# Down-projection seven-product scheme: partial sums kept in PSUM banks across products, with a new order for the last two products and new banks for the closing norm

A Trainium2 kernel in Tile, reviewed for correctness before it was run.

## The reference

~~~python
import math
import jax, jax.numpy as jnp
from jax import lax
import numpy as np
D_MODEL = 1024
BATCH = 1
SEQ = 1024
DEPTH = 1
DEC_BATCH = 8
DEC_SEQ = 8
PAST_LEN = 8192
PAGE_SIZE = 128
S5_WIDTH = D_MODEL // 2
S5_GROUP = 16
S5_GROUPS = S5_WIDTH // S5_GROUP
S5_STATE = 64
CM_WIDTH = D_MODEL - S5_WIDTH
CM_HEADS = 8
CM_HEAD_DIM = CM_WIDTH // CM_HEADS
CHUNK = 128
IN_WIDTH = S5_WIDTH + 2 * CM_WIDTH
MIX_WIDTH = S5_WIDTH + CM_WIDTH
D_FF = -(-8 * D_MODEL // (3 * 256)) * 256
EPS = 1e-6
DT_MIN = 1e-3
DT_MAX = 1e-1
kernel_name = "hymba_s5_chunkgmlp_decoder_step"
def rmsnorm(x, g):
    xf = x.astype(jnp.float32)
    r = lax.rsqrt(jnp.mean(xf * xf, axis=-1, keepdims=True) + EPS)
    return (xf * r * g.astype(jnp.float32)).astype(x.dtype)
def layernorm(x, g, b):
    xf = x.astype(jnp.float32)
    mu = jnp.mean(xf, axis=-1, keepdims=True)
    xc = xf - mu
    r = lax.rsqrt(jnp.mean(xc * xc, axis=-1, keepdims=True) + EPS)
    return (xc * r * g.astype(jnp.float32) + b.astype(jnp.float32)).astype(x.dtype)
def _complex_affine_combine(e1, e2):
    a1r, a1i, b1r, b1i = e1
    a2r, a2i, b2r, b2i = e2
    ar = a2r * a1r - a2i * a1i
    ai = a2r * a1i + a2i * a1r
    br = a2r * b1r - a2i * b1i + b2r
    bi = a2r * b1i + a2i * b1r + b2i
    return (ar, ai, br, bi)
def s5_mixer(xs, h0_re, h0_im, lam_re, lam_im, log_dt, b_re, b_im, c_re, c_im,
             d_skip, w_glu, b_glu):
    f32 = jnp.float32
    Bn, T, _ = xs.shape
    xf = xs.astype(f32)
    u = xf.reshape(Bn, T, S5_GROUPS, S5_GROUP)
    dt = jnp.exp(log_dt.astype(f32))[:, None]
    lr = lam_re.astype(f32)
    li = lam_im.astype(f32)
    mag = jnp.exp(lr * dt)
    ar = mag * jnp.cos(li * dt)
    ai = mag * jnp.sin(li * dt)
    den = lr * lr + li * li
    qr = ((ar - 1.0) * lr + ai * li) / den
    qi = (ai * lr - (ar - 1.0) * li) / den
    br_, bi_ = b_re.astype(f32), b_im.astype(f32)
    bbr = qr[..., None] * br_ - qi[..., None] * bi_
    bbi = qr[..., None] * bi_ + qi[..., None] * br_
    bu_r = jnp.einsum('btgi,gni->btgn', u, bbr)
    bu_i = jnp.einsum('btgi,gni->btgn', u, bbi)
    h0r = h0_re.astype(f32)
    h0i = h0_im.astype(f32)
    bu_r = bu_r.at[:, 0].add(ar * h0r - ai * h0i)
    bu_i = bu_i.at[:, 0].add(ar * h0i + ai * h0r)
    a_r = jnp.broadcast_to(ar, bu_r.shape)
    a_i = jnp.broadcast_to(ai, bu_i.shape)
    _, _, hr, hi = lax.associative_scan(_complex_affine_combine, (a_r, a_i, bu_r, bu_i), axis=1)
    y = (jnp.einsum('btgn,gon->btgo', hr, c_re.astype(f32))
         - jnp.einsum('btgn,gon->btgo', hi, c_im.astype(f32)))
    y = y.reshape(Bn, T, S5_WIDTH) + d_skip.astype(f32) * xf
    g = jax.nn.gelu(y)
    out = g * jax.nn.sigmoid(g @ w_glu.astype(f32) + b_glu.astype(f32))
    return out.astype(xs.dtype), hr[:, -1], hi[:, -1]
def chunk_mixer(uv, ln_g, ln_b, w_s, b_s):
    Bn, T, _ = uv.shape
    uv = jax.nn.gelu(uv)
    u = uv[..., :CM_WIDTH]
    v = layernorm(uv[..., CM_WIDTH:], ln_g, ln_b)
    Lc = T if T < CHUNK else CHUNK
    n_chunks = -(-T // Lc)
    Tp = n_chunks * Lc
    vp = jnp.pad(v, ((0, 0), (0, Tp - T), (0, 0)))
    vc = vp.reshape(Bn, n_chunks, Lc, CM_HEADS, CM_HEAD_DIM)
    mask = jnp.tril(jnp.ones((Lc, Lc), dtype=bool))
    w = jnp.where(mask[None], w_s[:, :Lc, :Lc], jnp.zeros((), w_s.dtype))
    mixed = jnp.einsum('hts,bcshd->bcthd', w, vc)
    mixed = mixed + jnp.transpose(b_s[:, :Lc])[None, None, :, :, None]
    mixed = mixed.reshape(Bn, Tp, CM_WIDTH)[:, :T]
    out = u * mixed
    start = ((T - 1) // CHUNK) * CHUNK
    return out, v[:, start:]
def swiglu(x, w_gate, w_up, w_down):
    return (jax.nn.silu(x @ w_gate) * (x @ w_up)) @ w_down
def setup_inputs(seed: int = 0) -> dict:
    key = jax.random.key(seed)
    ks = jax.random.split(key, 32)
    f32 = jnp.float32
    nrm = lambda k, shape, s: jax.random.normal(k, shape, f32) * s
    x_prompt = nrm(ks[0], (BATCH, SEQ, D_MODEL), 1.0)
    x_sample = nrm(ks[1], (DEC_BATCH, DEC_SEQ, D_MODEL), 1.0)
    state_s5_re = nrm(ks[2], (DEPTH, DEC_BATCH, S5_GROUPS, S5_STATE), 0.1)
    state_s5_im = nrm(ks[3], (DEPTH, DEC_BATCH, S5_GROUPS, S5_STATE), 0.1)
    norm1 = 1.0 + nrm(ks[4], (DEPTH, D_MODEL), 0.02)
    w_in = nrm(ks[5], (DEPTH, D_MODEL, IN_WIDTH), D_MODEL ** -0.5)
    lam_re = -0.5 * jnp.exp(nrm(ks[6], (DEPTH, S5_GROUPS, S5_STATE), 0.05))
    lam_im = jnp.broadcast_to(math.pi * jnp.arange(S5_STATE, dtype=f32),
                              (DEPTH, S5_GROUPS, S5_STATE)) + nrm(ks[7], (DEPTH, S5_GROUPS, S5_STATE), 0.01)
    log_dt = jax.random.uniform(ks[8], (DEPTH, S5_GROUPS), f32,
                                math.log(DT_MIN), math.log(DT_MAX))
    b_re = nrm(ks[9], (DEPTH, S5_GROUPS, S5_STATE, S5_GROUP), (2 * S5_GROUP) ** -0.5)
    b_im = nrm(ks[10], (DEPTH, S5_GROUPS, S5_STATE, S5_GROUP), (2 * S5_GROUP) ** -0.5)
    c_re = nrm(ks[11], (DEPTH, S5_GROUPS, S5_GROUP, S5_STATE), (2 * S5_STATE) ** -0.5)
    c_im = nrm(ks[12], (DEPTH, S5_GROUPS, S5_GROUP, S5_STATE), (2 * S5_STATE) ** -0.5)
    d_skip = nrm(ks[13], (DEPTH, S5_WIDTH), 1.0)
    w_glu = nrm(ks[14], (DEPTH, S5_WIDTH, S5_WIDTH), S5_WIDTH ** -0.5)
    b_glu = nrm(ks[15], (DEPTH, S5_WIDTH), 0.01)
    cm_ln_g = 1.0 + nrm(ks[16], (DEPTH, CM_WIDTH), 0.02)
    cm_ln_b = nrm(ks[17], (DEPTH, CM_WIDTH), 0.01)
    w_s = nrm(ks[18], (DEPTH, CM_HEADS, CHUNK, CHUNK), CHUNK ** -0.5)
    b_s = 1.0 + nrm(ks[19], (DEPTH, CM_HEADS, CHUNK), 0.01)
    g_s5 = 1.0 + nrm(ks[20], (DEPTH, S5_WIDTH), 0.02)
    g_cm = 1.0 + nrm(ks[21], (DEPTH, CM_WIDTH), 0.02)
    w_out = nrm(ks[22], (DEPTH, MIX_WIDTH, D_MODEL), MIX_WIDTH ** -0.5)
    norm2 = 1.0 + nrm(ks[23], (DEPTH, D_MODEL), 0.02)
    w_gate = nrm(ks[24], (DEPTH, D_MODEL, D_FF), D_MODEL ** -0.5)
    w_up = nrm(ks[25], (DEPTH, D_MODEL, D_FF), D_MODEL ** -0.5)
    w_down = nrm(ks[26], (DEPTH, D_FF, D_MODEL), D_FF ** -0.5)
    norm_f = 1.0 + nrm(ks[27], (D_MODEL,), 0.02)
    return {"x_prompt": x_prompt, "x_sample": x_sample,
            "state_s5_re": state_s5_re, "state_s5_im": state_s5_im,
            "norm1": norm1, "w_in": w_in, "lam_re": lam_re, "lam_im": lam_im,
            "log_dt": log_dt, "b_re": b_re, "b_im": b_im, "c_re": c_re, "c_im": c_im,
            "d_skip": d_skip, "w_glu": w_glu, "b_glu": b_glu,
            "cm_ln_g": cm_ln_g, "cm_ln_b": cm_ln_b, "w_s": w_s, "b_s": b_s,
            "g_s5": g_s5, "g_cm": g_cm, "w_out": w_out, "norm2": norm2,
            "w_gate": w_gate, "w_up": w_up, "w_down": w_down, "norm_f": norm_f}
def reference(x_prompt, x_sample, state_s5_re, state_s5_im, norm1, w_in, lam_re, lam_im,
              log_dt, b_re, b_im, c_re, c_im, d_skip, w_glu, b_glu, cm_ln_g, cm_ln_b,
              w_s, b_s, g_s5, g_cm, w_out, norm2, w_gate, w_up, w_down, norm_f):
    def layer(x, h0r, h0i, l):
        h = rmsnorm(x, norm1[l])
        p = h @ w_in[l]
        o_s5, hr, hi = s5_mixer(p[..., :S5_WIDTH], h0r, h0i, lam_re[l], lam_im[l], log_dt[l],
                                b_re[l], b_im[l], c_re[l], c_im[l], d_skip[l], w_glu[l], b_glu[l])
        o_cm, v_rows = chunk_mixer(p[..., S5_WIDTH:], cm_ln_g[l], cm_ln_b[l], w_s[l], b_s[l])
        mix = jnp.concatenate([rmsnorm(o_s5, g_s5[l]), rmsnorm(o_cm, g_cm[l])], axis=-1)
        x = x + mix @ w_out[l]
        x = x + swiglu(rmsnorm(x, norm2[l]), w_gate[l], w_up[l], w_down[l])
        return x, hr, hi, v_rows
    xp, xs = x_prompt, x_sample
    zeros_state = jnp.zeros((BATCH, S5_GROUPS, S5_STATE), jnp.float32)
    pr, pi_, pv, sr, si, sv = [], [], [], [], [], []
    for l in range(DEPTH):
        xp, hr, hi, vr = layer(xp, zeros_state, zeros_state, l)
        pr.append(hr); pi_.append(hi); pv.append(vr)
        xs, hr, hi, vr = layer(xs, state_s5_re[l], state_s5_im[l], l)
        sr.append(hr); si.append(hi); sv.append(vr)
    y_prompt = rmsnorm(xp, norm_f)
    y_sample = rmsnorm(xs, norm_f)
    return (y_prompt, y_sample, jnp.stack(pr), jnp.stack(pi_), jnp.stack(pv),
            jnp.stack(sr), jnp.stack(si), jnp.stack(sv))
_first_inputs = setup_inputs
def setup_inputs(seed=0):
    import zlib
    import numpy as np
    out = dict(_first_inputs(seed))
    spreads = {}
    factors = {'b_glu': 8.0,
     'cm_ln_g': 2.814,
     'cm_ln_b': 5.943,
     'b_s': 8.0,
     'g_s5': 5.256,
     'g_cm': 5.515,
     'norm2': 5.178,
     'norm_f': 3.095}
    for name, (base, spread) in spreads.items():
        noise = np.random.default_rng([zlib.crc32(name.encode()), seed]).standard_normal(out[name].shape)
        drawn = base * np.exp(spread * noise) if base else spread * noise
        out[name] = __import__('jax').numpy.asarray(drawn.astype(out[name].dtype))
    for name, factor in factors.items():
        out[name] = (out[name] * factor).astype(out[name].dtype)
    return out
_narrow_inputs = setup_inputs
def setup_inputs(seed=0):
    out = dict(_narrow_inputs(seed))
    wider = {'cm_ln_g': 3.17, 'cm_ln_b': 3.17, 'b_s': 6.17, 'g_s5': 3.38, 'g_cm': 3.37, 'norm_f': 3.5}
    for name, times in wider.items():
        mean = out[name].mean()
        out[name] = (mean + times * (out[name] - mean)).astype(out[name].dtype)
    return out
_drawn_inputs = setup_inputs
def setup_inputs(seed=0):
    import zlib
    import numpy as np
    out = dict(_drawn_inputs(seed))
    spreads = {}
    factors = {}
    for name, (base, spread) in spreads.items():
        noise = np.random.default_rng([zlib.crc32(name.encode()), seed]).standard_normal(out[name].shape)
        drawn = base * np.exp(spread * noise) if base else spread * noise
        out[name] = __import__('jax').numpy.asarray(drawn.astype(out[name].dtype))
    for name, factor in factors.items():
        out[name] = (out[name] * factor).astype(out[name].dtype)
    return out
~~~

## The kernel before

This version passed the check below.

Parts that the change does not touch are left out, as marked.

~~~python
import math
from contextlib import ExitStack
import numpy as np
import concourse.bass as bass
import concourse.tile as tile
from concourse import mybir
from concourse._compat import with_exitstack
F32 = mybir.dt.float32
F32R = mybir.dt.float32r
I32 = mybir.dt.int32
AF = mybir.ActivationFunctionType
ALU = mybir.AluOpType
PSUM = bass.MemoryType.PSUM
DRAM = bass.MemoryType.DRAM
D = 1024
NT = 1088
W = 512
NG = 32
NF = 22
CH = ((0, 384), (384, 384), (768, 320))
NH = 272
LAG = ((7, 4), (140, 3), (226, 2), (238, 3))
AHEAD = 4
EPS = 1e-6
FD = 2
XR = 6
U3 = 1
WG = 4, 5
WP = 2, 5
RG = 1, 2
GA = 1, 3
SQP = 3
SP = (1, 1, 3)
XP = (1, 1, 13)
E32 = float(np.float32(math.e))
ECOR = (math.e - E32) / E32
TWO_PI = 2.0 * math.pi
# ... lines 38 to 40 left out
MAGIC = 12582912.0
# ... lines 42 to 48 left out
SIN_C, COS_C = _sin_coef()
GP = {"norm1": (0, 8), "norm2": (8, 16), "normf": (16, 24), "gs5": (24, 28), "bglu": (28, 32),
      "gcm": (32, 36), "sgn": (36, 37), "nsgn": (37, 38), "lng": (38, 42), "lnb": (42, 46)}
class Arena:
    def __init__(self, name, a, tags):
        self.name, self.a, self.tags, self.n = name, a, tags, {}
    def tile(self, shape, dt, tag, name=None, bufs=None):
        off, size, cnt = self.tags[tag]
        i = self.n.get(tag, 0)
        self.n[tag] = i + 1
        n = int(np.prod(shape[1:]))
        off += (i % cnt) * size
        t = self.a[:, off:off + n]
        assert dt == self.a.dtype
        if len(shape) == 3:
            t = t.rearrange("p (a b) -> p a b", a=shape[1])
        return t
@with_exitstack
def layer_kernel(ctx: ExitStack, tc: tile.TileContext, A, O, dbg=None):
    nc = tc.nc
    V, S, P, PE, Q = nc.vector, nc.scalar, nc.gpsimd, nc.tensor, nc.sync
    def pool(name, side="left", bufs=1, space=None):
        kw = {"space": space} if space is not None else {"side": side, "reuse_waits": "tile"}
        st = ExitStack()
        return st.enter_context(tc.tile_pool(name=name, bufs=bufs, **kw)), st
    cst, _c = pool("cst")
    actp, _a = pool("act")
    rawp, _r = pool("raw")
    ctx.enter_context(_c)
    ctx.enter_context(_a)
    ctx.enter_context(_r)
    ps, _p = pool("ps", bufs=8, space=PSUM)
    ctx.enter_context(_p)
    dram, _d = pool("dr", space=DRAM)
    ctx.enter_context(_d)
    BANKS = {"mm": 4, "s5": 3, "sp": 1}
    def bank(name="b", tag="mm"):
        return ps.tile([128, 512], F32, tag=tag, name=name, bufs=BANKS[tag])
    xh = actp.tile([128, 8, NT], F32R, name="xh")
    xl = actp.tile([128, 8, NT], F32R, name="xl")
    gp = cst.tile([128, 46], F32, name="gp")
    idn = cst.tile([128, 128], F32, name="idn")
    ones = cst.tile([128, 128], F32, name="ones")
    epsc = cst.tile([128, 1], F32, name="epsc")
    warm = cst.tile([128, 1], F32, name="warm")
    us_d = dram.tile([4, 8, 16, 8, 136], F32, name="us_d")
    ys_d = dram.tile([4, 8, 16, 8, 136], F32, name="ys_d")
    def fmaj(d, m):
        return d[m].rearrange("t i g c -> (i g) t c")
    def tc2n(a, n0, n):
        return a[:, :, n0 // 8:(n0 + n) // 8].rearrange("p t c -> p c t")
    def nat(a):
        return a.rearrange("p (c t) -> p c t", t=8)
    def gcol(n, i):
        a = GP[n][0] + i
        return gp[:, a:a + 1]
    def raw(name, shape):
        n = int(np.prod(shape))
        t = rawp.tile([128, 1024], F32, tag="raw", name=name, bufs=3)[:, :n]
        if len(shape) == 2:
            t = t.rearrange("p (a b) -> p a b", a=shape[0])
        return t
    def split(src, hi, lo, eng=None):
        S.activation(hi, src, AF.Copy)
        return (eng or V).tensor_tensor(lo, src, hi.bitcast(F32), ALU.subtract)
    def mm3(p, wh, wl, ah, al, start, stop):
        PE.matmul(p, wh, ah, start=start, stop=False)
        PE.matmul(p, wh, al, start=False, stop=False)
        return PE.matmul(p, wl, ah, start=False, stop=stop)
    SQB = {"cw": 1, "prep": SQP}
    def tmp_sq(pl, n, name):
        return pl.tile([128, 384], F32, tag="sq", name=name, bufs=SQB.get(pl.name, 2))[:, :n]
    LAST = {}
    def sum_sq(sq, n, p=None, first=True, last=True):
        p = bank("ss", "sp")[:, :n] if p is None else p
        LAST["sum"] = PE.matmul(p, ones, sq, start=first, stop=last)
        return p
    def rsqrt_bc(pl, p, n, scale):
        a = pl.tile([128, NH], F32, "rsa") if isinstance(pl, Arena) and "rsa" in pl.tags else tmp_sq(pl, n, "rsa")
        y = pl.tile([128, 384], F32, tag="rsy", name="rsy")[:, :n]
        LAST["rsqrt"] = S.activation(y, p, AF.Abs_reciprocal_sqrt, scale=scale, bias=epsc)
        V.scalar_tensor_tensor(a, p, EPS / scale, y, op0=ALU.add, op1=ALU.mult)
        V.scalar_tensor_tensor(a, a, -0.5 * scale, y, op0=ALU.mult, op1=ALU.mult)
        V.scalar_tensor_tensor(y, a, 1.5, y, op0=ALU.add, op1=ALU.mult)
        return y
    def accum_sq(pl, acc, src, first):
        if first:
            S.activation(acc, src, AF.Square)
            return
        sq = tmp_sq(pl, int(np.prod(src.shape[1:])), "sq")
        if len(src.shape) == 3:
            sq = nat(sq)
        S.activation(sq, src, AF.Square)
        V.tensor_tensor(acc, acc, sq, ALU.add)
    lncp, lnc_st = pool("lnc", side="right")
    prep, prep_st = pool("prep", side="right")
    cwt, cw_st = pool("cw")
    cwr = cwt.tile([128, 6528], F32R, name="cwr")
    cwf = cwt.tile([128, 1536], F32, name="cwf")
    wqp = Arena("wq", cwr, {"wqh": (0, 1024, 3), "wql": (3072, 1024, 3)})
    cwp = Arena("cw", cwf, {"ur": (0, 384, 2), "sq": (768, 384, 1), "rsy": (1152, 384, 1)})
    s5p, s5_st = pool("s5")
    rB = lncp.tile([128, NT], F32, name="rB")
    r1c = lncp.tile([128, 9], F32, name="r1c")
    sqs = prep.tile([128, 384], F32, name="sqs")
    mhalf = lncp.tile([128, 16], F32, name="mhalf")
    V.memset(ones, 1.0)
# ... lines 156 to 158 left out
    s5i = prep.tile([128, 3, NG], F32, name="s5i")
    Q.dma_start(s5i, A["s5i"])
    Q.dma_start(gp, A["gp"])
    def pt(name, shape):
        return prep.tile([128] + list(shape), F32, tag=name, name=name)
    LR, LI, LD = s5i[:, 0, :], s5i[:, 1, :], s5i[:, 2, :]
# ... lines 165 to 176 left out
    WQ = {}
    def load_q(key, src, to=None):
        r = raw(f"w{key[0]}{key[1]}{key[2]}", (4, 256))
        Q.dma_start(r, src)
        h, l = to or [wqp.tile([128, 4, 256], F32R, tag=x, name=x) for x in ("wqh", "wql")]
# ... lines 182 to 189 left out
    GATE = {}
    def load_x(c, k2):
        n0, n = CH[c]
        r = prep.tile([128, 2, 384], F32, tag="xr", name="xr", bufs=XR)[:, :, 0:n]
        Q.dma_start(r, A["xT"][:, 2 * k2:2 * k2 + 2, n0:n0 + n])
        for i in range(2):
            k = 2 * k2 + i
            hs = xh[:, k, n0:n0 + n]
            S.activation(hs, r[:, i, :], AF.Copy, scale=gcol("norm1", k))
            GATE[c, k] = V.scalar_tensor_tensor(xl[:, k, n0:n0 + n], r[:, i, :], gcol("norm1", k), hs.bitcast(F32),
                                                op0=ALU.mult, op1=ALU.subtract)
            if c:
                accum_sq(prep, sqs[:, :n], r[:, i, :], k == 0)
            else:
                sq = tmp_sq(prep, n, "sq")
                S.activation(sq, r[:, i, :], AF.Square)
                N1["p"] = sum_sq(sq, n, N1.get("p"), k == 0, k == 7)
    N1 = {}
    def norm1_bc(c):
        n0, n = CH[c]
        y = rsqrt_bc(prep, sum_sq(sqs[:, :n], n) if c else N1["p"], n, 1.0 / D)
        V.tensor_copy(rB[:, n0:n0 + n], y)
    MM = {}
    def fm_group(q, c, tag="mm"):
        n0, n = CH[c]
        pp = [bank(f"pu{m}", tag)[:, :n] for m in range(2)]
        km = [(k, m) for k in range(8) for m in range(2)]
        for k, m in km if q == 0 else sorted(km, key=lambda x: x[1]):
            wh, wl = wq(q, k, slice(128 * m, 128 * m + 128))
            MM[q, c] = mm3(pp[m], wh, wl, xh[:, k, n0:n0 + n], xl[:, k, n0:n0 + n], k == 0, k == 7)
        return pp
    US = {}
    def s5_in(q, c):
        n0, n = CH[c]
        pp = fm_group(q, c, "s5" if c == 2 else "mm")
        for m in range(2):
            mt = 2 * q + m
            if c == 0:
                US[mt] = prep.tile([128, 8, 136], F32, tag="us", name="us", bufs=2)
# ... lines 229 to 248 left out
    h0 = s5p.tile([128, NG, 8], F32, name="h0")
    h0s = prep.tile([128, NG, 8], F32, name="h0s")
# ... lines 251 to 253 left out
    with tc.issue_after(GATE[GA].ins):
# ... lines 255 to 259 left out
        V.tensor_scalar(th[:, 8:10, :], th[:, 0:2, :], 256.0, None, op0=ALU.mult)
        kk, zz, sn, co = pt("kk", [10, NG]), pt("zz", [10, NG]), pt("sn", [10, NG]), pt("co", [10, NG])
        V.tensor_scalar(kk, th, 1.0 / TWO_PI, MAGIC, op0=ALU.mult, op1=ALU.add)
        V.tensor_scalar(kk, kk, -MAGIC, None, op0=ALU.add)
        for r in (RC1, RC2, RC3):
            V.scalar_tensor_tensor(th, kk, -r, th, op0=ALU.mult, op1=ALU.add)
        V.tensor_scalar(th, th, 0.5, None, op0=ALU.mult)
        V.tensor_tensor(zz, th, th, ALU.mult)
# ... lines 268 to 274 left out
        V.scalar_tensor_tensor(co, co, 1.0, sn, op0=ALU.add, op1=ALU.mult)
        V.scalar_tensor_tensor(kk, sn, -2.0, sn, op0=ALU.mult, op1=ALU.mult)
        V.tensor_scalar(sn, co, 2.0, None, op0=ALU.mult)
        V.tensor_scalar(co, kk, 1.0, None, op0=ALU.add)
        pc = s5p.tile([128, 9, NG], F32, name="pc")
        psn = s5p.tile([128, 9, NG], F32, name="psn")
# ... lines 281 to 295 left out
        mag8 = s5p.tile([128, NG], F32, name="mag8")
# ... lines 297 to 313 left out
        wr = s5p.tile([128, 8, NG], F32, name="wr")
        ws = s5p.tile([128, 8, NG], F32, name="ws")
# ... lines 316 to 330 left out
        fs = s5p.tile([128, NG, 9], F32, name="fs")
# ... lines 332 to 338 left out
        dsk = s5p.tile([16, NG], F32, name="dsk")
        Q.dma_start(dsk, A["dskip"])
        V.tensor_scalar(sn[:, 3:10, :], sn[:, 3:10, :], nsgn, None, op0=ALU.mult)
        e64 = s5p.tile([128, 2, NG], F32, name="e64")
# ... lines 343 to 345 left out
        for nm, lv, j0 in (("b", 3, 3), ("a", 3, 6)):
            n = 1 << lv
            tcn = s5p.tile([128, NG, n], F32, name=f"tc{nm}")
            tsn = s5p.tile([128, NG, n], F32, name=f"ts{nm}")
# ... lines 350 to 366 left out
    v = vup.tile([128, 9, W], F32, name="v")
    s5w, s5w_st = pool("s5w")
    mbs = [s5w.tile([128, 4, 8, 16], F32, name=f"mb{i}") for i in range(2)]
# ... lines 370 to 373 left out
    BUFS = {"U": 2, "bc": 2, "T": 2, "Q": 2, "S": 2, "W": 2, "C": 2, "I": 2, "H": 2}
    def wt(tag, name, shape):
        n = int(np.prod(shape))
        t = s5w.tile([128, n], F32, tag=tag, name=name, bufs=BUFS.get(tag, 1))
        if len(shape) == 2:
            return t.rearrange("p (a b) -> p a b", a=shape[0])
        return t.rearrange("p (a b c) -> p a b c", a=shape[0], b=shape[1])
    S5 = [{} for _ in range(8)]
    def s5_a(pi):
        g0 = 4 * pi
        gs = slice(g0, g0 + 4)
        U = S5[pi]["U"] = wt("U", "U", (4, 136))
# ... lines 386 to 401 left out
        QKf = QK.rearrange("p g t i -> p g (t i)")
        pb = bank("ptr", "s5")
        for g in range(4):
            PE.transpose(pb[:, 128 * g:128 * g + 128], PTf[:, g, :], idn)
        Pg = wt("G", "Pg", (4, 128))
        S.activation(Pg.rearrange("p g i -> p (g i)"), pb, AF.Copy)
        Ss = wt("S", "Ss", (4, 136))
        for h in range(2):
            sb = bank("sb", "s5")
            for g in range(2):
                PE.matmul(sb[:, 136 * g:136 * g + 136], Pg[:, 2 * h + g, :], U[:, 2 * h + g, :], start=True, stop=True)
            S.activation(Ss[:, 2 * h:2 * h + 2, :].rearrange("p g c -> p (g c)"), sb[:, 0:272], AF.Copy)
        V.tensor_tensor(fs[:, gs, 1:9], fs[:, gs, 1:9], Ss[:, :, 128:136], ALU.add)
        Sw = wt("W", "Sw", (4, 128))
        Q.dma_start(Sw[0:64], Ss[64:128, :, 0:128])
        swap = Q.dma_start(Sw[64:128], Ss[0:64, :, 0:128])
        kb = bank("kb", "s5")
        for g in range(4):
            PE.matmul(kb[0:16, 128 * g:128 * g + 128], PTf[:, g, 112:128], QKf[:, g, 0:128], start=True, stop=True)
        mb = mbs[pi % 2]
        S.activation(mb[0:16], kb[0:16, :].rearrange("p (g t i) -> p g t i", g=4, t=8), AF.Copy)
        dk = s5w.tile([16, 4, 16], F32, tag="dk", name="dk")
        V.tensor_tensor(dk, idn[0:16, 0:16].unsqueeze(1).to_broadcast([16, 4, 16]),
# ... lines 425 to 428 left out
        CO, SI = wt("C", "CO", (4, 128)), wt("I", "SI", (4, 128))
# ... lines 430 to 442 left out
        for i, x in enumerate((CO, SI)):
            S.activation(x[:, :, 0:63], x[:, :, 126:63:-1], AF.Copy, scale=(1.0, -1.0)[i])
            S.activation(x[:, :, 127:128], e64[:, i, gs].unsqueeze(2), AF.Copy)
        S5[pi].update(QKf=QKf, Ss=Ss, Sw=Sw, CO=CO, SI=SI)
    def s5_b(pi):
# ... lines 448 to 464 left out
    def s5_c(pi):
# ... lines 466 to 476 left out
        for h in range(2):
            yb = bank("yb", "s5")
            for g in range(2):
                o = yb[:, 136 * g:136 * g + 136]
                PE.matmul(o, mbf[:, 2 * h + g, :], U[:, 2 * h + g, :], start=True, stop=False)
                PE.matmul(o, QKf[:, 2 * h + g, 16:144], Hp[:, 2 * h + g, :], start=False, stop=True)
            S.activation(ys[:, 2 * h:2 * h + 2, :].rearrange("p g c -> p (g c)"), yb[:, 0:272],
                         AF.Gelu_apprx_tanh)
# ... lines 485 to 491 left out
    Q.dma_start(O["fs"], fs)
    if dbg and dbg.get("stop") == "s5":
        for st in (s5w_st, s5_st, cw_st, vu_st, lnc_st):
            st.close()
        return
    lgb = lncp.tile([128, 2 * W + 64], F32, tag="L", name="lgb")
    lng, lnb = lgb[:, 0:W], lgb[:, W:2 * W]
    bB = lncp.tile([128, 4, 128], F32, name="bB")
    bd = lncp.tile([128, 8, 64], F32, name="bd")
    mk = rawp.tile([128, 1024], I32, tag="raw", name="mk", bufs=3)[:, 0:192]
# ... lines 502 to 515 left out
    sqo = lncp.tile([128, NT], F32, tag="L", name="sqo")
    wT = lncp.tile([128, 8, 128], F32, name="wT")
# ... lines 518 to 521 left out
    for q in range(2):
        p = bank("rsw", "sp")
        with tc.issue_after(MM[RG].ins):
            PE.matmul(p, ones, wT[:, 4 * q:4 * q + 4, :].rearrange("p h t -> p (h t)"), start=True, stop=True)
        for i in range(4):
            m, h = divmod(4 * q + i, 2)
# ... lines 528 to 530 left out
    st = lncp.tile([128, 9, 6], F32, name="st")
    mv = lncp.tile([128, 9, 2], F32, name="mv")
    def v_quarter(q, j):
        p = bank("pv")
        for k in range(8):
            wh, wl = wq(q, k, slice(0, 256))
            mm3(p[:, 0:256], xh[:, k, tok(j)], xl[:, k, tok(j)], wh, wl, k == 0, k == 7)
        S.activation(v[:, j, 256 * (q - 2):256 * (q - 1)], p[:, 0:256], AF.Gelu_apprx_tanh, scale=r1c[:, j:j + 1])
    def ln(j):
# ... lines 540 to 549 left out
    def cm_out(q, c):
        n0, n = CH[c]
        pp = fm_group(q, c)
        for i in range(2):
            m = 2 * (q - 4) + i
            ur = cwp.tile([128, 384], F32, tag="ur", name="ur", bufs=2)[:, :n]
            V.tensor_tensor(ur, pp[i], rB[:, n0:n0 + n], ALU.mult)
            S.activation(ur, ur, AF.Gelu_apprx_tanh)
            p = bank("spt", "s5" if (q, c) > (5, 1) else "sp")[:, :n]
            for x in range(0, n, 128):
                j = (n0 + x) // 128
                r0, w = (0, wT) if j < 8 else (64, bd)
                for h in range(2):
                    PE.matmul(p[64 * h:64 * h + 64, x:x + 128 - r0], v[r0:128, j, 128 * m + 64 * h:128 * m + 64 * h + 64],
                              w[r0:128, 2 * m + h, :], start=True, stop=True)
            for om, o, w in om_blocks(m, c):
                d = [x[:, o:o + w] for x in (p, ur, sqo[:, n0:n0 + n])]
# ... lines 567 to 597 left out
    def cm_mix(c):
        n0, n = CH[c]
        rb = rsqrt_bc(cwp, sum_sq(sqo[:, n0:n0 + n], n), n, 1.0 / W)
        for m in range(4):
            for om, o, w in om_blocks(m, c):
# ... lines 603 to 614 left out
    fb = fbp.tile([128, 3072], F32R, name="fb")
    fbt = fbp.tile([128, 2 * NH], F32, name="fbt")
    WO = [(cwr[:, 1024 * i:1024 * i + 1024], cwr[:, 3072 + 1024 * i:4096 + 1024 * i]) for i in range(3)]
# ... lines 618 to 622 left out
    wgh = gl.tile([128, 4, W], F32R, name="wgh")
    wgl = gl.tile([128, 4, W], F32R, name="wgl")
# ... lines 625 to 629 left out
    for m in range(4):
        g5 = gl.tile([128, 8, 136], F32, name=f"g5{m}")
# ... lines 632 to 638 left out
    def glu(c):
        n0, n = CH[c]
        acc = ACC5[c] = gl.tile([128, 384], F32, tag="acc", name="acc", bufs=3)[:, :n]
        for m in range(4):
            p = bank("pg", "s5" if m % 2 else "mm")
            for k in range(4):
                mm3(p[:, :n], wgh[:, k, 128 * m:128 * m + 128], wgl[:, k, 128 * m:128 * m + 128],
                    xh[:, k, n0:n0 + n], xl[:, k, n0:n0 + n], k == 0, k == 3)
            sg = gl.tile([128, 384], F32, tag="sg", name="sg", bufs=2)[:, :n]
# ... lines 648 to 651 left out
    def glu_mix(c):
        n0, n = CH[c]
        rb = rsqrt_bc(gl, sum_sq(ACC5[c], n), n, 1.0 / W)
        for m in range(4):
            scaled_split(tc2n(G5[m], n0, n), gcol("gs5", m), nat(rb), nat(xh[:, m, n0:n0 + n]),
# ... lines 657 to 669 left out
    x1a = x1p.tile([128, 2, NT], F32, name="x1a")
# ... lines 671 to 674 left out
    for k, n in enumerate((7, 4, 2, 4, 7)):
        t = x1q.tile([128, n, NH], F32, tag=f"q{k}", name=f"x1q{k}")
        for j in range(n):
            X1B[divmod(i + j, 6)] = t[:, j, :]
        for c in range(i // 6, (i + n - 1) // 6 + 1):
            a, b = max(i, 6 * c), min(i + n, 6 * c + 6)
            X1RUN.setdefault(c, []).append((t[:, a - i:b - i, :], a - 6 * c, b - 6 * c))
        i += n
# ... lines 683 to 687 left out
    def wo_tile(halves, d, c):
        ns = slice(NH * c, NH * c + NH)
        p = bank("po", "s5" if d % 2 else "mm")[:, :NH]
        kk = [4 * half + k for half in halves for k in range(4)]
        sl = slice(128 * (d % 2), 128 * (d % 2) + 128)
        for k in kk:
            h, l = WQ["o", d // 2, k // 4]
            last = mm3(p, h[:, k % 4, sl], l[:, k % 4, sl], xh[:, k, ns], xl[:, k, ns], k == kk[0], k == kk[-1])
        V.tensor_tensor(x1v(d, c), x1v(d, c), p, ALU.add)
        return last
    n = 0
    for q in range(4):
        for c in range(2):
            for i in range(2):
                last = wo_tile((1,), 2 * q + i, c)
                n += 1
                if n in (6, 11):
                    with tc.issue_after(last.ins):
                        glu_mix(n // 5)
        load_wo(0, q, q)
    gl_st.close()
    fap, fa_st = pool("fa")
    ex = fap.tile([128, 6528], F32R, name="ex")
    def ht(i, dt=F32):
        return fap.tile([128, 1088], dt, tag=f"h{i}", name=f"h{i}")
    fnp = Arena("fn", cwf, {"sq": (0, NH, 2), "rsa": (544, NH, 1), "rsy": (816, NH, 1)})
    x1_d = dram.tile([6, 128, NT], F32, name="x1_d")
# ... lines 715 to 717 left out
    XS = {}
# ... lines 719 to 727 left out
    SQX = {c: [x, 0] for c, x in enumerate((fbt[:, 0:NH], fbt[:, NH:2 * NH], cwf[:, 1088:1088 + NH], fbt[:, 0:NH]))}
    def wo_last(halves, d, c):
# ... lines 730 to 734 left out
        else:
            sq = fnp.tile([128, NH], F32, "sq")
            S.activation(sq, x1v(d, c), AF.Square)
            if n == 7 and c == 3:
                SQX[c].append(sq)
            else:
# ... lines 741 to 744 left out
    def x_prep(c):
        s, half = divmod(c, 2)
        p = sum_sq(SQX[c][0], NH, None, True, c < 3)
        if c == 3:
            sum_sq(SQX[c][2], NH, p, False, True)
        rb = rsqrt_bc(fnp, p, NH, 1.0 / D)
        if half == 0:
            hb[:] = [ht(i).rearrange("p (k n) -> p k n", k=4) for i in range(5)]
        for m in range(8):
            LAST["h"] = V.scalar_tensor_tensor(hb[2 * half + m // 4][:, m % 4, :], x1v(m, c), gcol("norm2", m), rb, op0=ALU.mult, op1=ALU.mult)
            if half and m == 3:
                V.tensor_tensor(hb[0], hb[2], hb[0], ALU.subtract)
        if half == 0:
# ... lines 758 to 792 left out
    hid_d = dram.tile([3, 2, 7, 128, 4, NH], F32, name="hid_d")
    QD = [("gu", i, w) for i in range(11) for w in range(2)] + [("dn", g, dp) for g in range(3) for dp in range(4)]
    NQ = len(QD)
    KK = (4, 4, 3)
    N1Q = 22
    def quad_src(q, half):
        ty, a, b = QD[q]
        if ty == "gu":
            return A["w_gate" if b == 0 else "w_up"][a, half], 4
        return (A["w_d8"][a, b, half], 4) if a < 2 else (A["w_d6"][b, half], 3)
    RAW = {}
    def load_raw(q, half):
        if q < NQ:
            src, kk = quad_src(q, half)
            r = raw(f"q{q}{half}", (kk, 256))
            Q.dma_start(r, src)
            RAW[q, half] = r
    st0 = x1q.tile([128, 7, NH], F32, tag="q0", name="st0")
    wa = x1q.tile([128, 1024], F32R, tag="q1", name="wa")
    wb = x1q.tile([128, 1024], F32R, tag="q3", name="wb")
    st1 = x1q.tile([128, 7, NH], F32, tag="q4", name="st1")
    WS = {f"f{i}": fb[:, 1024 * i:1024 * i + 1024] for i in range(3)}
    WS["a"], WS["b"] = wa, wb
    for i in range(5):
        WS[f"h{i}"] = ht(i, F32R)[:, 0:1024]
    for k, w in WS.items():
        w = w.rearrange("p (s k f) -> p s k f", s=2, k=4)
        WS[k] = w[:, 0], w[:, 1]
    for i in range(2):
        WS[f"x{i}"] = [x[:, :, 128 * i:128 * i + 128] for x in XS[0, 0]]
    tS0 = x1q.tile([128, 512], F32, tag="q2", name="tS")
    ST = [st0, st1]
    TT = [cwf[:, 512 + NH * i:512 + NH * i + NH] for i in range(3)] + [fbt[:, 0:NH], fbt[:, NH:2 * NH]]
    def allowed(n):
        q = n // 7
        base = ["f0", "f1", "f2"]
        if q == 0:
            return base + ["a", "b"]
        if q < N1Q - 1:
            return base + ["a", "b", "h2", "h3", "h4", "h0", "h1"]
        if q < N1Q:
            return base + ["a", "b", "h2", "h3", "h4"]
        return base + ["h2", "h3", "h4"] + ["x0", "x1"] * (q == NQ - 1)
    def lag(n):
        return next(l for m, l in LAG if n < m)
    NOPS = 7 * NQ
    units = sorted([(n, n, 0) for n in range(NOPS)] + [(n + lag(n) + 0.5 if n < NOPS - 7 else NOPS, n, 1) for n in range(NOPS)])
    upos = {(n, s): i for i, (_, n, s) in enumerate(units)}
    free, WSL, ppos = {k: -1 for k in WS}, {}, {}
    free.update(f2=-4, a=-3, b=-2, **{f"x{i}": upos[NOPS - 7, 0] for i in range(2)})
    for n in range(NOPS):
        k = min(allowed(n), key=lambda x: free[x])
        WSL[n] = k
        ppos[n] = max(free[k] + 1, upos[max(n - AHEAD, 0), 0])
        assert ppos[n] <= upos[n, 0], (n, k)
        free[k] = upos[n, 1]
    for n in range(2, NOPS, 7):
        m = max(ppos[n], ppos[n + 1])
        assert m <= upos[n, 0]
        ppos[n] = ppos[n + 1] = m
    for n in range(1, NOPS):
        ppos[n] = max(ppos[n], ppos[n - 1])
    preps = {}
    for n in range(NOPS):
        preps.setdefault(ppos[n], []).append(n)
    WOP = {}
    def wsplit(n, src, kk):
        h, l = (x[:, 0:kk] for x in WS[WSL[n]])
        with tc.issue_after(LAST["h"].ins) if n in WG else ExitStack():
            split(src, h, l, P if n in WP else V)
        WOP[n] = (h, l)
    def prep(n):
        q, pi = divmod(n, 7)
        r0, r1 = RAW[q, 0], RAW[q, 1]
        kk = r0.shape[1]
        a11, a21, a12, a22 = r0[:, :, 0:128], r0[:, :, 128:256], r1[:, :, 0:128], r1[:, :, 128:256]
        tS = (tS0 if q < N1Q else cwf[:, 0:512]).rearrange("p (k f) -> p k f", k=4)[:, 0:kk]
        if pi == 0:
            wsplit(n, a11, kk)
            P.tensor_tensor(tS, a21, a22, ALU.add)
        elif pi == 1:
            wsplit(n, a12, kk)
        elif pi == 2:
            wsplit(n + 1, tS, kk)
            P.tensor_tensor(tS, tS, a11, ALU.subtract)
            wsplit(n, tS, kk)
            P.tensor_tensor(a21, a11, a21, ALU.subtract)
            P.tensor_tensor(a12, a12, tS, ALU.subtract)
        elif pi == 3:
            load_raw(q + 1, 0)
        elif pi == 4:
            wsplit(n, a21, kk)
            load_raw(q + 1, 1)
        elif pi == 5:
            wsplit(n, a22, kk)
        else:
            wsplit(n, a12, kk)
    cnt = {"u": 0, "st": 0, "hr": 0, "t": 0}
    def nxt(key, lst):
        cnt[key] += 1
        return lst[(cnt[key] - 1) % len(lst)]
    STT, TMP = {}, {}
    def gu_evac(i, w, p, s, m):
        if (i, s) not in STT:
            STT[i, s] = nxt("st", ST)
        st = STT[i, s]
        c11, c21, c12, c22 = st[:, 0], st[:, 1], st[:, 4], st[:, 6]
        u, b, a = st[:, 2], st[:, 3], st[:, 5]
        def done(dst, src):
            if w == 0:
                with tc.issue_after(LAST["rsqrt"].ins):
                    S.activation(dst, src, AF.Silu)
            else:
                V.tensor_tensor(dst, dst, src, ALU.mult)
        d11, d12, d22, d21 = (a, b, a, u) if w else (c11, c12, c22, u)
        if p == 0:
            S.activation(u, m, AF.Copy)
        elif p == 1:
            V.tensor_tensor(d11, u, m, ALU.add)
            done(c11, d11)
        elif p == 2:
            V.tensor_tensor(u, u, m, ALU.add)
        elif p == 3:
            V.tensor_tensor(d12, u, m, ALU.add)
        elif p == 4:
            V.tensor_tensor(d22, d12, m, ALU.add)
            done(c22, d22)
            V.tensor_tensor(u, u, m, ALU.add)
        elif p == 5:
            V.tensor_tensor(u, u, m, ALU.add)
            done(c21, u)
        else:
            V.tensor_tensor(d12, d12, m, ALU.add)
            done(c12, d12)
            if w:
                P.tensor_tensor(st[:, 3], c12, c11, ALU.subtract)
                P.tensor_tensor(st[:, 2], c22, st[:, 3], ALU.subtract)
                P.tensor_tensor(st[:, 4], c22, c12, ALU.subtract)
                P.tensor_tensor(st[:, 5], c21, st[:, 2], ALU.subtract)
                g, j = divmod(i, 4)
                Q.dma_start(hid_d[g, s, :, :, j, :].rearrange("q p n -> p q n"), st)
    def x1f(d, n0):
        if d < 2:
            return x1a[:, d, n0:n0 + NH]
        return X1R[d // 2][:, d % 2, n0:n0 + NH]
    def dn_evac(g, dp, p, s, m):
        x11, x21, x12, x22 = (x1f(2 * dp + i, 544 * s + NH * j) for j in range(2) for i in range(2))
        if p == 0:
            TMP[s] = [nxt("t", TT), None]
        if p == 3:
            TMP[s][1] = nxt("t", TT)
        u, b = TMP[s]
        if p == 0:
            S.activation(u, m, AF.Copy)
        elif p == 1:
            V.tensor_tensor(x11, x11, m, ALU.add)
            V.tensor_tensor(x11, x11, u, ALU.add)
        elif p == 2:
            V.tensor_tensor(u, u, m, ALU.add)
        elif p == 3:
            V.tensor_tensor(b, u, m, ALU.add)
            V.tensor_tensor(x12, x12, b, ALU.add)
        elif p == 4:
            V.tensor_tensor(x22, x22, m, ALU.add)
            V.tensor_tensor(x22, x22, b, ALU.add)
            V.tensor_tensor(u, u, m, ALU.add)
            V.tensor_tensor(x21, x21, u, ALU.add)
        elif p == 5:
            V.tensor_tensor(x21, x21, m, ALU.add)
        else:
            V.tensor_tensor(x12, x12, m, ALU.add)
    def unit(n, s):
        q, p = divmod(n, 7)
        ty, a, b = QD[q]
        kk = 4 if ty == "gu" else KK[a]
        tag = ("mm", "s5", "mm", "s5", "mm", "sp", "mm", "s5")[cnt["u"] % 8]
        cnt["u"] += 1
        m = bank("u", tag)[:, :NH]
        (wh, wl), (ah, al) = WOP[n], XS[p, s]
        for k in range(kk):
            mm3(m, wh[:, k, :], wl[:, k, :], ah[:, k, :], al[:, k, :], k == 0, k == kk - 1)
        (gu_evac if ty == "gu" else dn_evac)(a, b, p, s, m)
    def load_h(g, p, s):
        cnt["hr"] += 1
        r = ht(cnt["hr"] % 2).rearrange("p (k n) -> p k n", k=4)[:, 0:KK[g]]
        Q.dma_start(r, hid_d[g, s, p, :, 0:KK[g], :])
        h, l = XS[p, s]
        split(r, h[:, 0:KK[g]], l[:, 0:KK[g]])
    SQ4, ACC = [], []
    def acc_final(dp, c):
        if not ACC:
            for lst, i in ((SQ4, 0), (ACC, 1)):
                t = ht(i)
                lst += [t[:, NH * j:NH * j + NH] for j in range(4)]
        a = ACC[c]
        for i in range(2):
            xs = x1f(2 * dp + i, NH * c)
            if dp + i == 0:
                S.activation(a, xs, AF.Square)
                continue
            sq = nxt("sq", SQ4)
            S.activation(sq, xs, AF.Square)
            V.tensor_tensor(a, a, sq, ALU.add)
    cnt["sq"] = 0
    def scale_final(dp, s):
        for d in (2 * dp, 2 * dp + 1):
            xs = (x1a[:, d, :] if dp == 0 else X1R[dp][:, d % 2, :])[:, 544 * s:544 * s + 544]
            S.activation(xs, xs, AF.Copy, scale=gcol("normf", d))
    def last_sq(c):
        for i in range(2):
            sq = nxt("sq", SQ4)
            S.activation(sq, x1f(6 + i, NH * c), AF.Square)
            LSQ[c, i] = sq
    LSQ = {}
    def finish(c):
        p = sum_sq(ACC[c], NH, None, True, False)
        for i in range(2):
            sum_sq(LSQ[c, i], NH, p, False, i == 1)
        t = rawp.tile([128, 1024], F32, tag="raw", name="rs", bufs=3)
        rb = rsqrt_bc(Arena("fin", t, {"rsa": (0, NH, 1), "rsy": (NH, NH, 1)}), p, NH, 1.0 / D)
        ns = slice(NH * c, NH * c + NH)
        for dp in (2, 0, 1):
            xs = (X1R[dp] if dp else x1a)[:, :, ns]
            V.tensor_tensor(xs, xs, rb.unsqueeze(1).to_broadcast([128, 2, NH]), ALU.mult)
            Q.dma_start(O["yT"][2 * dp:2 * dp + 2, :, ns].rearrange("m p n -> p m n"), xs)
        for d in (6, 7):
            xs = x1f(d, NH * c)
            V.scalar_tensor_tensor(xs, xs, gcol("normf", d), rb, op0=ALU.mult, op1=ALU.mult)
        Q.dma_start(O["yT"][6:8, :, ns].rearrange("m p n -> p m n"), X1R[3][:, :, ns])
    load_raw(0, 0)
    load_raw(0, 1)
    X1R = {}
    fin = {min(upos[NOPS - 2 + c % 2, c // 2] + FD, len(units) - 2 + c % 2): c for c in range(4)}
    first = dict(LAST)
    for i, (_, n, s) in enumerate(units):
        for m in preps.get(i, ()):
            prep(m)
        with tc.issue_after(first["sum"].ins) if i == U3 else ExitStack():
            unit(n, s)
        q, p = divmod(n, 7)
        ty, a, b = QD[q]
        g = 0 if q == N1Q - 1 else a + 1 if ty == "dn" and b == 3 else None
        if g is not None and g < 3:
            load_h(g, p, s)
        if n == 7 * N1Q - 1 and s == 1:
            x1q_st.close()
            x1r, x1r_st = pool("x1r", side="right")
            for dp in (1, 2, 3):
                X1R[dp] = x1r.tile([128, 2, NT], F32, name=f"x1r{dp}")
                Q.dma_start(X1R[dp], x1_d[2 * dp - 2:2 * dp].rearrange("m p n -> p m n"))
            S.activation(warm, X1R[1][:, 0, 0:1], AF.Abs_reciprocal_sqrt, scale=0.0, bias=epsc)
        if ty == "dn" and a == 2 and p == 6 and b < 3:
            acc_final(b, 2 * s)
            acc_final(b, 2 * s + 1)
        if ty == "dn" and a == 2 and b and p == SP[b - 1]:
            scale_final(b - 1, s)
        if q == NQ - 1 and p >= 5:
            last_sq(2 * s + p - 5)
        if i in fin:
            finish(fin[i])
    for st_ in (x1r_st, x1_st, fa_st, fb_st, cw_st):
        st_.close()
S5P = np.arange(512).reshape(4, 8, 16).transpose(0, 2, 1).reshape(-1)
def lay(inp):
    f = {k: np.asarray(x) for k, x in inp.items()}
    one = lambda n: np.ascontiguousarray(f[n][0])
    xt = np.concatenate([f["x_prompt"][0], f["x_sample"].reshape(64, D)])
    A = {"xT": xt.T.reshape(8, 128, NT).transpose(1, 0, 2)}
    col = lambda a: a.reshape(-1, 128).T
    sgn = np.repeat(np.float32([-1.0, 1.0]), 64)[:, None]
    A["gp"] = np.concatenate([col(one("norm1")), col(one("norm2")), col(f["norm_f"]), col(one("g_s5")[S5P]),
# ... lines 1064 to 1096 left out
    tt, bb = np.tile(np.arange(8), 8), np.repeat(np.arange(8), 8)
# ... lines 1098 to 1104 left out
OUTS = {"yT": (8, 128, NT), "fs": (128, NG, 9), "cvp": (128, W), "cvs": (64, W)}
def unlay(R):
    y = R["yT"].reshape(D, NT).T
    yp, ys = y[:1024].reshape(1, 1024, D), y[1024:].reshape(8, 8, D)
    fs = R["fs"]
    sp = [fs[64 * i:64 * i + 64, :, 0].T[None, None] for i in range(2)]
    ss = [fs[64 * i:64 * i + 64, :, 1:].transpose(2, 1, 0)[None] for i in range(2)]
    cvp, cvs = R["cvp"].reshape(1, 1, 128, W), R["cvs"].reshape(1, 8, 8, W)
    return tuple(np.ascontiguousarray(x) for x in (yp, ys, sp[0], sp[1], cvp, ss[0], ss[1], cvs))
def kernel(**inputs):
    import concourse.bacc as _bacc
    from concourse.bass_utils import run_bass_kernel_spmd as _run
    nc = _bacc.Bacc("TRN2", target_bir_lowering=False, num_devices=1)
    arrays, A, O = {}, {}, {}
    for name, a in lay(inputs).items():
        arrays[f"in_{name}_dram"] = a
        A[name] = nc.dram_tensor(f"in_{name}_dram", a.shape, mybir.dt.from_np(a.dtype), kind="ExternalInput").ap()
    for name, shape in OUTS.items():
        O[name] = nc.dram_tensor(f"out_{name}_dram", shape, F32, kind="ExternalOutput").ap()
    with tile.TileContext(nc, schedule_with_timeline_sim=True) as tc:
        layer_kernel(tc, A, O)
    r = _run(nc, [arrays], core_ids=[0])
    return unlay({n: r.results[0][f"out_{n}_dram"] for n in OUTS})
~~~

## The change

The down projection builds each 2x2 block of its output from seven products. Until now the sums shared between those products were held in SBUF temporaries. The change accumulates them in three PSUM banks per token half and adds each bank's running value straight into the residual, one vector add per product. In the last quad the final two products trade places, and the closing norms use an `s5` and an `sp` bank in turn, so that the tail overlaps better.

~~~diff
--- before.py
+++ after.py
@@ -110,12 +110,12 @@
         return t
     def split(src, hi, lo, eng=None):
         S.activation(hi, src, AF.Copy)
         return (eng or V).tensor_tensor(lo, src, hi.bitcast(F32), ALU.subtract)
-    def mm3(p, wh, wl, ah, al, start, stop):
-        PE.matmul(p, wh, ah, start=start, stop=False)
-        PE.matmul(p, wh, al, start=False, stop=False)
-        return PE.matmul(p, wl, ah, start=False, stop=stop)
+    def mm3(p, wh, wl, ah, al, start, stop, **kw):
+        PE.matmul(p, wh, ah, start=start, stop=False, **kw)
+        PE.matmul(p, wh, al, start=False, stop=False, **kw)
+        return PE.matmul(p, wl, ah, start=False, stop=stop, **kw)
     SQB = {"cw": 1, "prep": SQP}
     def tmp_sq(pl, n, name):
         return pl.tile([128, 384], F32, tag="sq", name=name, bufs=SQB.get(pl.name, 2))[:, :n]
     LAST = {}
@@ -835,9 +835,11 @@
         return base + ["h2", "h3", "h4"] + ["x0", "x1"] * (q == NQ - 1)
     def lag(n):
         return next(l for m, l in LAG if n < m)
     NOPS = 7 * NQ
-    units = sorted([(n, n, 0) for n in range(NOPS)] + [(n + lag(n) + 0.5 if n < NOPS - 7 else NOPS, n, 1) for n in range(NOPS)])
+    SWAP = {NOPS - 2: NOPS - 1, NOPS - 1: NOPS - 2}
+    units = sorted([(SWAP.get(n, n), n, 0) for n in range(NOPS)]
+                   + [(n + lag(n) + 0.5 if n < NOPS - 7 else NOPS + SWAP.get(n, n), n, 1) for n in range(NOPS)])
     upos = {(n, s): i for i, (_, n, s) in enumerate(units)}
     free, WSL, ppos = {k: -1 for k in WS}, {}, {}
     free.update(f2=-4, a=-3, b=-2, **{f"x{i}": upos[NOPS - 7, 0] for i in range(2)})
     for n in range(NOPS):
@@ -890,9 +892,9 @@
     cnt = {"u": 0, "st": 0, "hr": 0, "t": 0}
     def nxt(key, lst):
         cnt[key] += 1
         return lst[(cnt[key] - 1) % len(lst)]
-    STT, TMP = {}, {}
+    STT = {}
     def gu_evac(i, w, p, s, m):
         if (i, s) not in STT:
             STT[i, s] = nxt("st", ST)
         st = STT[i, s]
@@ -934,44 +936,29 @@
     def x1f(d, n0):
         if d < 2:
             return x1a[:, d, n0:n0 + NH]
         return X1R[d // 2][:, d % 2, n0:n0 + NH]
+    DNB = {}
+    def dn_bank(p, s):
+        if p in (0, 1, 3):
+            DNB["ACAB"[p], s] = bank("u" + "acab"[p], "mm" if p < 2 else "s5")[:, :NH]
+        return DNB["ACABAAB"[p], s]
     def dn_evac(g, dp, p, s, m):
         x11, x21, x12, x22 = (x1f(2 * dp + i, 544 * s + NH * j) for j in range(2) for i in range(2))
-        if p == 0:
-            TMP[s] = [nxt("t", TT), None]
-        if p == 3:
-            TMP[s][1] = nxt("t", TT)
-        u, b = TMP[s]
-        if p == 0:
-            S.activation(u, m, AF.Copy)
-        elif p == 1:
-            V.tensor_tensor(x11, x11, m, ALU.add)
-            V.tensor_tensor(x11, x11, u, ALU.add)
-        elif p == 2:
-            V.tensor_tensor(u, u, m, ALU.add)
-        elif p == 3:
-            V.tensor_tensor(b, u, m, ALU.add)
-            V.tensor_tensor(x12, x12, b, ALU.add)
-        elif p == 4:
-            V.tensor_tensor(x22, x22, m, ALU.add)
-            V.tensor_tensor(x22, x22, b, ALU.add)
-            V.tensor_tensor(u, u, m, ALU.add)
-            V.tensor_tensor(x21, x21, u, ALU.add)
-        elif p == 5:
-            V.tensor_tensor(x21, x21, m, ALU.add)
-        else:
-            V.tensor_tensor(x12, x12, m, ALU.add)
+        x = (x11, x11, x12, x22, x22, x21, x12)[p]
+        V.tensor_tensor(x, x, m, ALU.add)
     def unit(n, s):
         q, p = divmod(n, 7)
         ty, a, b = QD[q]
         kk = 4 if ty == "gu" else KK[a]
         tag = ("mm", "s5", "mm", "s5", "mm", "sp", "mm", "s5")[cnt["u"] % 8]
         cnt["u"] += 1
-        m = bank("u", tag)[:, :NH]
+        m = bank("u", tag)[:, :NH] if ty == "gu" else dn_bank(p, s)
+        first, last = (True, True) if ty == "gu" else (p in (0, 1, 3), p in (1, 5, 6))
         (wh, wl), (ah, al) = WOP[n], XS[p, s]
         for k in range(kk):
-            mm3(m, wh[:, k, :], wl[:, k, :], ah[:, k, :], al[:, k, :], k == 0, k == kk - 1)
+            mm3(m, wh[:, k, :], wl[:, k, :], ah[:, k, :], al[:, k, :], first and k == 0, last and k == kk - 1,
+                skip_group_check=ty == "dn")
         (gu_evac if ty == "gu" else dn_evac)(a, b, p, s, m)
     def load_h(g, p, s):
         cnt["hr"] += 1
         r = ht(cnt["hr"] % 2).rearrange("p (k n) -> p k n", k=4)[:, 0:KK[g]]
@@ -1004,9 +991,9 @@
             S.activation(sq, x1f(6 + i, NH * c), AF.Square)
             LSQ[c, i] = sq
     LSQ = {}
     def finish(c):
-        p = sum_sq(ACC[c], NH, None, True, False)
+        p = sum_sq(ACC[c], NH, bank("ss", ("s5", "sp")[c % 2])[:, :NH], True, False)
         for i in range(2):
             sum_sq(LSQ[c, i], NH, p, False, i == 1)
         t = rawp.tile([128, 1024], F32, tag="raw", name="rs", bufs=3)
         rb = rsqrt_bc(Arena("fin", t, {"rsa": (0, NH, 1), "rsy": (NH, NH, 1)}), p, NH, 1.0 / D)
@@ -1021,9 +1008,9 @@
         Q.dma_start(O["yT"][6:8, :, ns].rearrange("m p n -> p m n"), X1R[3][:, :, ns])
     load_raw(0, 0)
     load_raw(0, 1)
     X1R = {}
-    fin = {min(upos[NOPS - 2 + c % 2, c // 2] + FD, len(units) - 2 + c % 2): c for c in range(4)}
+    fin = {min(upos[NOPS - 2 + c % 2, c // 2] + FD, len(units) - 1 - c % 2): c for c in range(4)}
     first = dict(LAST)
     for i, (_, n, s) in enumerate(units):
         for m in preps.get(i, ()):
             prep(m)
~~~

## The check

The check is the build for the chip, then a run in the instruction-level simulator with its race detector on. The run must end, and the outputs must be finite and agree with the reference within bounds. The ways it can end:

A. it passes
B. a data race: two accesses to the same memory (SBUF, PSUM or DRAM) that nothing orders, a PSUM bank conflict among them
C. a semaphore race: a wait that different increments can meet, or an increment or clear that is not ordered with a wait and can change what the wait sees
D. deadlock or hang: instructions wait on each other for ever, whether the build finds the cycle, the simulator stops, or the run times out
E. NaN or inf turns up in an output or on the way
F. wrong values: finite, but they differ from the reference by more than the check allows
G. a read of memory that was never written or still holds another tile's data, or an access out of bounds
H. the build refuses the kernel: no space, an operand or instruction that the hardware rules do not allow, or a check of the builder such as low-precision accumulation
I. the chip stops the program with an error

## The review, before the run

**Algebra.** The old code gives x11 = m0+m1, x12 = m0+m2+m3+m6, x22 = m0+m2+m3+m4 and x21 = m0+m2+m4+m5. In the new code `"ACABAAB"` makes bank A hold m0, then m0+m2, then m0+m2+m4, then m0+m2+m4+m5. Bank B holds m3, then m3+m6, and C holds m1. With `x = (x11, x11, x12, x22, x22, x21, x12)[p]` the adds are:
- x11 gets m0 and m1.
- x12 gets (m0+m2) and (m3+m6).
- x22 gets m3 and (m0+m2+m4).
- x21 gets the full A.

All four match.

**Accumulate flags.** `first` holds for p in (0,1,3), so each bank is opened once, at `k == 0`. `last` holds for p in (1,5,6), so each is closed once. Each tile is a whole bank (`[128, 512]` F32), so no other group's start can clear its bits. The Trainium skill's PSUM page allows a synchronised read of a partial sum inside a group. Vector reads leave the bits alone, so p2, p4, p5 and p6 add.

**Ordering on a bank.** PE writes A, V reads it in `V.tensor_tensor(x, x, m, ALU.add)`, and PE writes it again in a later product. All accesses go through the tracked tile, so both directions get waits. The add has only one PSUM input.

**Slots.** For `mm` (4 banks), away from the tail, A(q,0) lives over positions 7q to 7q+5 and C(q,0) at 7q+1. A(q,1) lives from 7q+2.5 to 7q+7.5, and C(q,1) at 7q+3.5. At most three further `mm` tiles are allocated during any A's life. The tightest case is A(32,1), last used at 232.5, after C(32,1), A(33,0) and C(33,0). Four slots suffice even in strict rotation. The two gate/up units left over after dn starts have indices 307 and 309, tags `s5` and `sp`. For `s5` (3 banks), two B tiles overlap at most. No held bank needs a new slot of its own tag to finish, so there is no cycle.

**`DNB` keys.** Each letter and half is overwritten only at p0, p1 or p3 of the next quad, after that half's earlier users. The order within a half stays monotone where the lag goes from 2 to 3.

**Swap against weight preparation.** NOPS = 238. `upos[237,0]` = 467 and `upos[236,0]` = 468. The slot walk gives `ppos` = 454, 457, 460, 460, 460, 461, 463 for n = 231 to 237. So `prep(237)` at 463 precedes its use at 467, and the asserts hold. x0 and x1 become free after unit 459 and are refilled at 460.

**Tail.** In half 1, p6 is index 474 and p5 is 475. `fin` becomes {469: 1, 470: 0, 474: 3, 475: 2}, with four distinct keys.
- `last_sq` at p6 needs x12 and x22; x22 was finished at p4.
- `last_sq` at p5 needs x11 and x21; both are complete.
- Each `finish` follows its `last_sq`.
- The four `SQ4` buffers are reused at 474 and 475, after the reads at 469 and 470.
- `scale_final(2, s)` at p3 precedes both finishes of its half.
- The `ss` tiles in `s5` fall at 470 and 475, with B(33,1) at 472, so slots are available.

**Names.** `first` and `last` in `unit` are locals, so the outer `first["sum"]` is untouched. `TMP` has no remaining user. `TT` is merely unused. `X1R` exists before dp = 1 starts, and dp = 0 uses `x1a` only.

**Numerics.** The same terms are summed in fp32; only the association changes.

**Least trust.** The place is `skip_group_check=ty == "dn"`. The builder must accept the keyword, and the simulator must then allow a vector read of a group that is not yet stopped. The flag is set on every matmul of these groups, including the starts, which is the consistent use.

Chances: A 87%, B 2%, C 1%, D 2%, E 1%, F 2%, G 2%, H 2%, I 1%.

Forecast: A.

## The result

The version passed the check. It also gave the right result on a Trainium2 chip.

## Which parts matter

Each of these was run through the same check:

- the change without its part at lines 894 to 894 (from `STT, TMP = {}, {}`) of the kernel before: passed the check

## Why

The version passed the check and gave the right result on a Trainium2 chip. The rest is read from the code, except where a run is named.

**Products and destinations.** The old arithmetic is x11 = m0+m1, x12 = m0+m2+m3+m6, x22 = m0+m2+m3+m4, x21 = m0+m2+m4+m5. `DNB["ACABAAB"[p], s]` puts m0, m2, m4, m5 in bank A, m1 in C, and m3, m6 in B. `x = (x11, x11, x12, x22, x22, x21, x12)[p]` adds the bank's running value, so x12 gets (m0+m2) and then (m3+m6). x22 gets m3 and then (m0+m2+m4). A slip such as x12 instead of x22 at p3 would count m3 twice in x12 and drop it from x22 (not run).

**Opening and continuing a sum.** `p in (0, 1, 3)` with `k == 0` starts each bank once, and later products add because the start flag is off. The Trainium skill's PSUM page says a start clears the written-bits of a whole bank in the quadrants written, not only the columns written. Each tile is `[128, 512]` F32, one whole bank, so C's start at p1 cannot touch A's bits. At 272 columns each, A and C would not fit in one 512-column bank; had they been narrow enough to share one, C's start would have let m2 overwrite m0 (not run).

**Reading an unfinished sum.** A is read at p0, p2 and p4 before its stop at p5. The same page allows a synchronised read in mid-group, and vector accesses do not change the bits. The matmuls and `V.tensor_tensor(x, x, m, ALU.add)` name the same tile, so Tile orders p0's read before p2's write and p2's write before its read. With `skip_group_check=ty == "dn"` the build and simulator accepted this. Whether they would refuse it without the flag is not run.

**Two halves in flight.** Half 1 starts at 7q+2.5 in the dn quads before the last, while half 0 still needs A until 7q+5. The key contains `s`; keyed by letter alone, half 0's p4 would have added into half 1's bank (not run).

**Slots.** The A tile held over the most units is A(32,1), live from 226.5 to 232.5. C(32,1), A(33,0) and C(33,0) are first written in that span: four tiles for four banks. Each A(q,0) in the dn quads before the last meets the same count, with C(q,0), A(q,1) and C(q,1). `s5` holds at most two B tiles from the dn quads at once, in three banks, so no bank waits for a later user of its own tag.

**The swap.** In the last quad p6 runs before p5. They are independent: p5 uses A and x21, p6 uses B and x12. The slot plan uses `upos`, which includes the swap, so preparation of 237 at index 463 precedes its use at 467. `fin` had to change with it: it becomes {469: 1, 470: 0, 474: 3, 475: 2}. The old `len(units) - 2 + c % 2` would have called `finish(2)` at 474, before `last_sq(2)` at 475 fills `LSQ[2, i]`, and the build would have stopped on a missing key (not run).

**What the left-out run says.** Keeping `STT, TMP = {}, {}` also passed. `TMP` has no remaining user, so this only confirms that deleting it is inert. It does not isolate the accumulation, the swap or the bank choice, and nothing shown gives a time for either version.

## On a chip

A simulator pass alone does not show that the silicon's written-bits let p2, p4, p5 and p6 add after vector reads in mid-group. The Trainium skill's PSUM page says that such synchronised reads are allowed, and also that a bit cleared by another group's start gives wrong numbers without an error. Here the reported run on a Trainium2 chip gave the right result, which settles it for that run. Nothing shown gives a speed, or the result of repeated runs.

## The review in hindsight

The forecast was right. The deciding steps were the expansion of the seven products per bank ("All four match") and the check that each bank is opened once and is a whole bank, so that no other start can clear its bits. The `mm` count singled out the one place where the change of lag stretches A's life, "A(32,1), last used at 232.5", and recounting gives four tiles there. Its word "tightest" is too strong, because A(q,0) in each dn quad before the last also sees three further tiles. The `fin` keys and the ordering of `last_sq` before `finish` also recount correctly.

The review put its least trust in `skip_group_check`. The pass answers only that the keyword and the mid-group reads were accepted with the flag set. The review also listed the `fin` result without saying that the swap forces this edit: with the old expression `finish(2)` would look up `LSQ` before it is filled. This is an omission, not an error.

## What to carry to other kernels

When partial sums move from SBUF temporaries into PSUM, expand every output as a sum of products, and check that the first matmul of each sum, and no later one, carries the start, and that the sum shares its bank with no other open sum. A synchronised read in mid-group is allowed by the Trainium skill's PSUM page, and the check accepted it here with `skip_group_check` set on every matmul of the sum, but the buffer must be keyed by every stream in flight, and its longer life counted against the tag's slots in first-write order. When loop trips change places, recompute every table keyed on their position, such as a schedule of closing steps.
